# A change to a kernel

A Trainium2 kernel in raw Bass. Each change is traced through the code before it is run; then its result is given, and at the end why.

## The inputs

From the reference program:

~~~python
D_MODEL = 1024
BATCH = 1
SEQ = 512
DEPTH = 1
DEC_BATCH = 8
DEC_SEQ = 8
PAST_LEN = 1024
PAGE_SIZE = 128
N_ATT_HEADS = 16
ATT_HEAD_DIM = 64
N_KV_HEADS = 4
GQA = N_ATT_HEADS // N_KV_HEADS
ATT_WIDTH = N_ATT_HEADS * ATT_HEAD_DIM
KV_WIDTH = 2 * N_KV_HEADS * ATT_HEAD_DIM
BLK = 64
N_SEL = 16
WINDOW = 512
N_BRANCH = 3
Q_BLOCK = 128
N_BUCKETS = 32
MAX_DISTANCE = 128
SSD_HEADS = 16
SSD_HEAD_DIM = 64
SSD_INNER = SSD_HEADS * SSD_HEAD_DIM
SSD_GROUPS = 2
SSD_STATE = 128
CONV_W = 4
CONV_DIM = SSD_INNER + 2 * SSD_GROUPS * SSD_STATE
CHUNK = 128
D_MIX = ATT_WIDTH + SSD_INNER
D_FF = 2816
IN_SPLITS = (ATT_WIDTH, KV_WIDTH, KV_WIDTH, KV_WIDTH, N_BRANCH * N_ATT_HEADS, SSD_INNER, CONV_DIM, SSD_HEADS)
D_IN = ATT_WIDTH + 3 * KV_WIDTH + N_BRANCH * N_ATT_HEADS + SSD_INNER + CONV_DIM + SSD_HEADS
EPS = 1e-6
kernel_name = 'hymba_nsa_ssd_macaron_step'
~~~

The reference program's inputs, by name, type and shape:

~~~text
x_prompt: float32 [1, 512, 1024]
x_sample: float32 [8, 8, 1024]
cache_cmp_kv: float32 [1, 80, 128, 4, 2, 64]
cache_slc_kv: float32 [1, 80, 128, 4, 2, 64]
cache_win_kv: float32 [1, 8, 512, 4, 2, 64]
state_ssm: float32 [1, 8, 16, 64, 128]
state_conv: float32 [1, 8, 3, 1536]
page_table: int32 [8, 8]
rel_table: float32 [32, 16]
ffn1_pre: float32 [1, 1024]
ffn1_post: float32 [1, 1024]
ffn1_w_in: float32 [1, 1024, 5632]
ffn1_w_out: float32 [1, 2816, 1024]
mix_pre: float32 [1, 1024]
mix_post: float32 [1, 1024]
w_in: float32 [1, 1024, 5184]
w_out: float32 [1, 2048, 1024]
att_out_norm: float32 [1, 1024]
cmp_pe: float32 [1, 64, 2, 64]
w_cmp: float32 [1, 64, 2, 64, 64]
conv_w: float32 [1, 4, 1536]
conv_b: float32 [1, 1536]
dt_bias: float32 [1, 16]
a_log: float32 [1, 16]
d_skip: float32 [1, 16]
ssd_norm: float32 [1, 1024]
ffn2_pre: float32 [1, 1024]
ffn2_post: float32 [1, 1024]
ffn2_w_in: float32 [1, 1024, 5632]
ffn2_w_out: float32 [1, 2816, 1024]
~~~

## The kernel

This version passes the check below. Parts that the changes do not touch are left out, as marked.

~~~python
from contextlib import ExitStack
import numpy as np
import concourse.bass as bass
from concourse import mybir
F32 = mybir.dt.float32
I32 = mybir.dt.int32
F32R = mybir.dt.float32r
ALU = mybir.AluOpType
ACT = mybir.ActivationFunctionType
AXX = mybir.AxisListType.X
D_MODEL, SEQ, DEC_BATCH, DEC_SEQ, PAST_LEN, PAGE = 1024, 512, 8, 8, 1024, 128
N_HEADS, HD, N_KV, GQA = 16, 64, 4, 4
ATT_WIDTH, KV_WIDTH = 1024, 512
BLK, WINDOW, N_BUCKETS, MAX_DISTANCE = 64, 512, 32, 128
SSD_HEADS, SSD_GROUPS, SSD_STATE, CONV_W = 16, 2, 128, 4
SSD_INNER, CONV_DIM, D_MIX, D_FF, N_BRANCH = 1024, 1536, 2048, 2816, 3
# ... lines 17 to 20 left out
P = 128
NS = DEC_BATCH * DEC_SEQ
T = SEQ + NS
TILES = [(i * P, P) for i in range(SEQ // P)] + [(SEQ, NS)]
KD = D_MODEL // P
KF = D_FF // P
KC_XBC = CONV_DIM // P
PAGES = PAST_LEN // PAGE
ALL_PAGES = DEC_BATCH * PAGES
# ... lines 30 to 54 left out
def constants():
# ... lines 56 to 66 left out
    block = (2 * (order % PAGES) + order // PAGES).astype(np.float32)
    forced = (block == 0) | (block == 15)
    rows = np.zeros((P, 3, 16), np.float32)
# ... lines 70 to 73 left out
IDENT, TRI, ONES, BTRI, BONES, GROUP = range(6)
# ... lines 75 to 84 left out
        self.eng, self.sem, self.n, self.base, self.per = eng, sem, 0, None, 0
# ... lines 86 to 97 left out
def build(nc, io, out):
    with ExitStack() as ctx:
# ... lines 100 to 102 left out
        def sem(name, lasting=False):
            s = nc.alloc_semaphore(name)
            if not lasting:
                stage_sems.append(s)
            return s
# ... lines 108 to 111 left out
        xT = sb("xT", [P, KD, T])
# ... lines 113 to 131 left out
        PS = ctx.enter_context(nc.psum_tensor("PS", [P, 8, 512], F32))
        def at(o, *dims):
            n = int(np.prod(dims))
            assert o + n <= AW, (o, n)
            v = arena[:, o:o + n]
            if len(dims) == 1:
                return v
            names = "abcd"[:len(dims)]
            return v.rearrange("p (" + " ".join(names) + ") -> p " + " ".join(names),
                               **{c: d for c, d in zip(names[1:], dims[1:])})
        ident = sq6[:, IDENT, :]
        scr_r = nc.dram_tensor("scr_r", (N_HEADS, LEN_R), F32)
        scr_o = nc.dram_tensor("scr_o", (N_BRANCH, NS, ATT_WIDTH), F32)
        scr_t = nc.dram_tensor("scr_t", (N_HEADS, P, LEN_T), F32)
        scr_w = nc.dram_tensor("scr_w", (N_HEADS, LEN_W), F32)
        G1PRE, G1POST, GMPRE, GMPOST, GATT, GSSD, G2PRE, G2POST = range(8)
# ... lines 148 to 154 stand in the diff
            o = ALL_PAGES * 512 + P
            QD = 32
            wbd = [at(o + s * QD * P, QD, 2, 64) for s in range(2)]
            ck = at(o + 2 * QD * P, 2, N_KV, ALL_PAGES)
            s_z, s_t, s_k, s_pe, s_added, s_vc, mm, s_ck, ld_p = (
# ... lines 160 to 179 left out
            with nc.Block() as block:
# ... lines 181 to 203 left out
                def _(pool):
                    for s in range(2):
                        pool.memset(wbd[s][0:64, :, 1, :], 0.0).then_inc(s_z, 1)
                @block.scalar
                def _(act):
# ... lines 209 to 237 left out
                    act.activation(small[:, 2, :], small[:, 1, :], ACT.Exp).then_inc(s_ch, 1)
                    act.wait_ge(s_ch, 1)
# ... lines 240 to 245 stand in the diff
                            for half in range(2):
                                act.dma_start(wbd[q - 2][half * 64:half * 64 + 64, :, half, :],
                                              kh[:, QD * q:QD * q + QD, :]).then_inc(ld_w[q - 2], 16)
                @block.tensor
                def _(pe):
# ... lines 251 to 268 left out
                    for i, (t0, n) in enumerate(TILES):
                        for q in range(2):
# ... lines 271 to 274 left out
                            for j in range(4):
                                m = pe.transpose(PS[:, u % 2, j * P:j * P + n],
# ... lines 277 to 282 stand in the diff
                    for q in range(4):
                        pe.wait_ge(ld_w[q % 2], 32 * (q // 2 + 1))
                        for j in range(QD):
                            c, d = (QD * q + j) // 64, (QD * q + j) % 64
                            rhs = bass.AP(pg.tensor, pg.offset + c * 64 + d, [pg.ap[0], [P, NCOL]])
                            m = pe.matmul(PS[:, 2 + c, 0:NCOL], wbd[q % 2][:, j, :, :].rearrange("p a b -> p (a b)"), rhs,
                                          start=(d == 0), stop=(d == 63))
                        m.then_inc(mm, 1)
                    pe.wait_ge(s_ck, 2)
                    for h in range(N_KV):
                        m = pe.transpose(PS[0:ALL_PAGES, 6, h * P:(h + 1) * P], ck[:, 1, h, :], ident)
                    m.then_inc(s_t, 1)
                @block.vector
                def _(dve):
                    dve.memset(tabl[0:33, :], MASKED).then_inc(s_tab, 1)
# ... lines 298 to 311 left out
                    for i, (t0, n) in enumerate(TILES):
                        for q in range(2):
                            dve.wait_ge(s_mm, 4 + u)
                            dve.tensor_copy(xT[:, 4 * q:4 * q + 4, t0:t0 + n],
                                            PS[:, u % 2, :].rearrange("p (j n) -> p j n", j=4)[:, :, 0:n]).then_inc(s_ev, 1)
                            u += 1
                    dve.wait_ge(s_ev, 13)
# ... lines 319 to 324 stand in the diff
                        dve.wait_ge(s_added, c + 1)
                        dve.tensor_scalar(ck[:, c, :, :], PS[:, 2 + c, 0:N_KV * ALL_PAGES].rearrange("p (n h) -> p h n", h=N_KV),
                                          pe_c[:, c:c + 1], None, ALU.add).then_inc(s_ck, 1)
                    dve.wait_ge(s_t, 1)
                    dve.tensor_copy(vc_all[:, :, :].rearrange("n a (h e) -> n h a e", h=N_KV),
                                    PS[0:ALL_PAGES, 6, :].rearrange("n (h a e) -> n h a e", h=N_KV, a=2)).then_inc(s_vc, 1)
        class Split:
            def __init__(self, name, o, *dims):
                n = int(np.prod(dims))
                self.h, self.l = part(name + "_h", o, *dims, dt=F32R), part(name + "_l", o + n, *dims, dt=F32R)
                self.h_f32 = self.h.bitcast(F32)
        HALF = T // 2
# ... lines 337 to 347 left out
        class Norm:
# ... lines 349 to 351 left out
            def square(self, act, k):
                if k >= 3:
                    act.wait_ge(self.acc, k - 2)
                act.activation(sqr[:, k % 2, :] if k else sacc[:, :], self.src[:, k, :], ACT.Square,
                               scale=D_MODEL ** -0.5).then_inc(self.sq, 1)
            def add(self, dve, k):
                dve.wait_ge(self.sq, k + 1)
                if k > 1:
                    dve.wait_ge(self.acc, k - 1)
                dve.tensor_tensor(sacc[:, :], sacc[:, :], sqr[:, k % 2, :], ALU.add).then_inc(self.acc, 1)
            def total(self, pe):
                pe.wait_ge(self.acc, KD - 1)
                for half in range(2):
                    m = pe.matmul(PS[:, 6 + half, 0:HALF], sq6[:, ONES, :], sacc[:, half * HALF:(half + 1) * HALF], start=True, stop=True)
                m.then_inc(self.tot, 1)
            def take_root(self, act):
                act.wait_ge(self.tot, 1)
                act.activation(cut(rstd[:, :]), both(6), ACT.Sqrt, bias=eps_sb[:, 0:1]).then_inc(self.root, 1)
            def invert(self, dve):
# ... lines 371 to 377 stand in the diff
            land, s_h, s_l, mm = ([sem(f"{tag}_{n}{s}") for s in range(2)] for n in ("land", "wh", "wl", "mm"))
            done, ev, s_src_h, s_src, s_w, s_res = (sem(f"{tag}_{n}") for n in ("done", "ev", "xh", "xl", "scaled", "res"))
            nrm = Norm(tag + "_post", y)
            wv = w.rearrange("(k p) n -> p k n", p=P)
            with nc.Block() as block:
                @block.sync
                def _(sp):
                    for m in turns(sp, True, KD):
                        for s in range(2):
                            if not known(m):
                                sp.wait_ge(s_l[s], m)
                            sp.dma_start(raw[s], wv[:, s * kp:(s + 1) * kp, bass.ds(m * P, P)]).then_inc(land[s], 16)
                        if beside is not None:
                            beside(sp, m)
                @block.tensor
                def _(pe):
                    for i in turns(pe, True, KD // 2):
                        for c in range(2):
                            m = 2 * i + c
                            for s in range(2):
# ... lines 398 to 400 left out
                                for k in range(kp):
                                    if source is not None and known(m) and m == 0:
                                        pe.wait_ge(s_src, s * kp + k + 1)
# ... lines 404 to 409 stand in the diff
                        act.wait_ge(land[s], (m + 1) * 16)
                        if not (known(m) and m == 0):
                            act.wait_ge(mm[s], m)
                        act.copy(ws[s].h, raw[s]).then_inc(s_h[s], 1)
                    for s in range(2):
                        round_piece(s, 0)
                    if source is not None:
                        for k in range(kc):
                            act.copy(x.h[:, k, :], source[:, k, :]).then_inc(s_src_h, 1)
                    for m in range(KD):
                        if m + 1 < KD:
                            for s in range(2):
                                round_piece(s, m + 1)
# ... lines 423 to 428 stand in the diff
                        dve.wait_ge(s_h[s], m + 1)
# ... lines 430 to 446 left out
                    for k in range(KD):
                        dve.scalar_tensor_tensor(y[:, k, :], y[:, k, :], gT[:, 8 * gain + k:8 * gain + k + 1],
                                                 rstd[:, :], ALU.mult, ALU.mult).then_inc(s_w, 1)
                        if k:
                            dve.wait_ge(s_w, k)
                            dve.tensor_tensor(xT[:, k - 1, :], xT[:, k - 1, :], y[:, k - 1, :], ALU.add).then_inc(s_res, 1)
                    dve.wait_ge(s_w, KD)
                    dve.tensor_tensor(xT[:, KD - 1, :], xT[:, KD - 1, :], y[:, KD - 1, :], ALU.add).then_inc(s_res, 1)
        def copies(sp, m):
            sp.dma_start(scr_t.ap()[bass.ds(2 * m, 2), :, :], scr_r.ap()[bass.ds(2 * m, 2), FIRST_T:FIRST_T + LEN_T].unsqueeze(1)
# ... lines 457 to 463 stand in the diff
            ws = [Split(f"{tag}_w{side}", o + side * 2 * KD * P, KD, P) for side in range(2)]
            raw = [part(f"{tag}_raw{side}", o + (4 + side) * KD * P, KD, P) for side in range(2)]
            o += 6 * KD * P
            silu = [part(f"{tag}_silu{c}", o + c * T, T) for c in range(2)]
# ... lines 468 to 474 stand in the diff
                @block.sync
                def _(sp):
                    for c in turns(sp, True, KF):
                        for side in range(2):
                            if not known(c):
                                sp.wait_ge(s_l[side], c)
# ... lines 481 to 487 stand in the diff
                            for side in range(2):
                                pe.wait_ge(s_l[side], c + 1)
                                if side == 0 and not (known(c) and c < 2):
# ... lines 491 to 495 left out
                                m.then_inc(mm[side], 1)
                @block.scalar
                def _(act):
                    def round_piece(side, c):
                        act.wait_ge(land[side], (c + 1) * 16)
# ... lines 501 to 511 stand in the diff
                    for i in turns(act, False, KF // 2):
                        for j in range(2):
                            c = 2 * i + j
                            last = known(c) and c == KF - 1
# ... lines 516 to 524 left out
                def _(dve):
                    def rest_of_piece(side, c):
                        dve.wait_ge(s_h[side], c + 1)
                        dve.tensor_tensor(ws[side].l, raw[side], ws[side].h_f32, ALU.subtract).then_inc(s_l[side], 1)
# ... lines 529 to 538 stand in the diff
                        dve.scalar_tensor_tensor(xt[k % 3], xT[:, k, :], gT[:, 8 * pre + k:8 * pre + k + 1],
                                                 rstd[:, :], ALU.mult, ALU.mult).then_inc(s_x, 1)
# ... lines 541 to 544 left out
                    for i in turns(dve, False, KF // 2):
                        for j in range(2):
# ... lines 547 to 557 left out
                            dve.wait_ge(s_hh, c + 1)
                            row = bass.ds(c, 1)
# ... lines 560 to 566 stand in the diff
        O_NAT = O_Q + 8 * T
        O_SM = O_NAT + 3 * 5 * 512
        O_Z = O_SM + 5 * 64
# ... lines 570 to 579 stand in the diff
            raw = [part(f"mq_raw{s}", -(-O_END // 8) * 8 + s * KD * P, KD, P) for s in range(2)]
            land_q = [sem(f"mq_land_q{s}") for s in range(2)]
            def load_q(sp, pair, g):
# ... lines 583 to 589 stand in the diff
            s_sw, mm, ev, s_st, s_mm2, s_ev2 = (sem("mk_" + n) for n in ("sw", "mm", "ev", "st", "mm2", "ev2"))
            with nc.Block() as block:
                @block.sync
                def _(sp):
# ... lines 594 to 604 left out
                    for br in range(3):
# ... lines 606 to 611 left out
                        else:
                            for b in range(DEC_BATCH):
                                sp.dma_start(out["s_win_kv"][0, b, WINDOW - DEC_SEQ:WINDOW].rearrange("t h c d -> t (h c d)"),
                                               nat[b * 8:b * 8 + 8, 2, 4, :]).then_inc(s_out, 16)
# ... lines 616 to 622 stand in the diff
                        for k in range(KD):
                            m = pe.matmul(PS[0:n, 6, i * 64:(i + 1) * 64], xn[:, k, t0:t0 + n], smw[:, k, :],
# ... lines 625 to 627 left out
                    for br in range(3):
                        pe.wait_ge(land[br % 2], 16 * (br // 2 + 1))
                        for i, (t0, n) in enumerate(TILES):
                            if u >= 4:
                                pe.wait_ge(ev, u - 3)
                            for k in range(KD):
                                m = pe.matmul(PS[0:n, u % 4, :], xn[:, k, t0:t0 + n], kvw[br % 2][:, k, :],
                                              start=(k == 0), stop=(k == KD - 1))
                            m.then_inc(mm, 1)
                            u += 1
# ... lines 638 to 646 stand in the diff
                    for br in range(3):
                        for i, (t0, n) in enumerate(TILES):
                            act.wait_ge(mm, u + 1)
                            act.copy(nat[0:n, br, i, :], PS[0:n, u % 4, :]).then_inc(ev, 1)
# ... lines 651 to 658 stand in the diff
                                                 rstd[:, :], ALU.mult, ALU.mult).then_inc(s_xn, 1)
                    for k in range(KD):
# ... lines 661 to 666 left out
            land, s_h, s_l, mm, ev = ([sem(f"mq_{n}{s}") for s in range(2)] for n in ("land", "wh", "wl", "mm", "ev"))
# ... lines 668 to 671 left out
            with nc.Block() as block:
                @block.sync
                def _(sp):
                    with nc.allow_non_contiguous_dma(reason="rows of 256 bytes"):
                        with sp.Fori(1, GQA) as g:
                            for pair in range(2):
                                sp.wait_ge(s_l[pair], g)
                                load_q(sp, pair, g)
                    with sp.Fori(0, NC) as i:
                        for s in range(2):
                            sp.wait_ge(s_l[s], i + GQA)
                            sp.dma_start(raw[s], w_in[:, :, bass.ds(COL_Z + (2 * i + s) * P, P)]).then_inc(land[s], 16)
# ... lines 684 to 703 left out
                def _(act):
                    act.dma_start(stn, io["state_conv"].rearrange("a b w n -> (a b w) n")).then_inc(s_in, 16)
                    def round_piece(s, n, land_sem, value):
                        act.wait_ge(land_sem, value)
                        if not (known(n) and n == 0):
                            act.wait_ge(mm[s], n)
                        act.copy(ws[s].h, raw[s]).then_inc(s_h[s], 1)
# ... lines 711 to 755 left out
        def finish_out():
            ynat = at(0, 5, D_MODEL)
            mm, ev = sem("fo_mm"), sem("fo_ev")
# ... lines 759 to 771 left out
                def _(dve):
                    u = 0
                    for i, (t0, n) in enumerate(TILES):
                        for q in range(2):
                            dve.wait_ge(mm, u + 1)
                            dve.tensor_copy(ynat[0:n, i, 512 * q:512 * q + 512], PS[0:n, u % 4, :]).then_inc(ev, 1)
                            u += 1
                @block.sync
                def _(sp):
                    for i in range(5):
                        sp.wait_ge(ev, 2 * i + 2)
                        if i < 4:
                            sp.dma_start(out["y_prompt"][0, i * P:(i + 1) * P, :], ynat[:, i, :]).then_inc(s_out, 16)
                        else:
                            sp.dma_start(out["y_sample"].rearrange("b t d -> (b t) d"), ynat[0:NS, 4, :]).then_inc(s_out, 16)
                        outs[0] += 1
                    sp.wait_ge(s_out, 16 * outs[0])
        s_out = sem("outputs", True)
        outs = [0]
        def conv():
            cv = [at(O_END, XP), at(O_END + XP, XP)]
            last = at(O_END + 2 * XP, KC_XBC, 27)
            rows = at(O_OT + 8 * T, CONV_DIM)[0:27, :]
# ... lines 795 to 819 left out
                def _(act):
                    for k in range(KC_XBC):
                        act.wait_ge(s_cv, 8 * (k // 2) + 7 + k % 2)
                        c = cv[k % 2]
                        act.activation(uT[:, k, 0:SEQ], c[:, 0:SEQ], ACT.Silu)
                        act.activation(uT[:, k, SEQ:T].rearrange("p (b t) -> p b t", t=DEC_SEQ),
                                       c[:, XP_S:XP].rearrange("p (b r) -> p b r", r=XP_RUN)[:, :, 0:DEC_SEQ],
                                       ACT.Silu).then_inc(s_u, 1)
                    act.activation(zT[:, :, :], zT[:, :, :], ACT.Silu).then_inc(s_z, 1)
                @block.gpsimd
                def _(pool):
                    pool.tensor_copy(last[:, :, 0:PAD], xp[:, :, XP_S - PAD:XP_S]).then_inc(s_last, 1)
                    pool.tensor_copy(last[:, :, PAD:27].rearrange("p k (b w) -> p k b w", w=PAD),
                                     xp[:, :, XP_S:XP].rearrange("p k (b r) -> p k b r", r=XP_RUN)[:, :, :, DEC_SEQ:XP_RUN]
                                     ).then_inc(s_last, 1)
                @block.tensor
                def _(pe):
                    pe.wait_ge(s_last, 2)
                    for k in range(KC_XBC):
                        m = pe.transpose(PS[0:27, k // 4, (k % 4) * P:(k % 4 + 1) * P], last[:, k, :], ident)
                    m.then_inc(s_t, 1)
                @block.sync
                def _(sp):
                    sp.wait_ge(s_row, 3)
                    sp.dma_start(out["p_conv"].rearrange("a b w n -> (a b w) n"), rows[0:PAD, :]).then_inc(s_out, 16)
                    sp.dma_start(out["s_conv"].rearrange("a b w n -> (a b w) n"), rows[PAD:27, :]).then_inc(s_out, 16)
                    outs[0] += 2
                    sp.wait_ge(s_out, 16 * outs[0])
        def ssd():
# ... lines 849 to 873 left out
            with nc.Block() as block:
# ... lines 875 to 1011 left out
                def _(dve):
# ... lines 1013 to 1033 left out
                    for c, (t0, n) in enumerate(TILES):
# ... lines 1035 to 1103 left out
                        if not sample:
# ... lines 1105 to 1111 left out
                            for g in range(2):
                                sv = st[:, 8 * g:8 * g + 8, :].rearrange("p a b -> p (a b)")
                                dve.tensor_tensor(sv, sv, PS[:, 2 + g, :], ALU.add).then_inc(S["sup"], 1)
                    dve.wait_ge(S["pst"], 1)
                    dve.wait_ge(s_ho[0], 16 * ((DEC_BATCH + 2) // 3))
                    for g in range(2):
# ... lines 1118 to 1125 stand in the diff
                        dve.tensor_tensor(oT[:, 8 + k, :], oT[:, 8 + k, :], zT[:, k, :], ALU.mult).then_inc(s_g, 1)
                    for g in range(2):
                        dve.wait_ge(s_root, 2 * g + 2)
                        dve.reciprocal(gs[g], gs[g]).then_inc(s_r, 1)
# ... lines 1130 to 1146 left out
                def _(pe):
                    for k in range(8):
                        pe.wait_ge(s_sq, k + 1)
                        g = k // 4
                        pe.matmul(PS[:, 2 * g, :], sq6[:, ONES, :], sqr[:, k % 2, 0:SEQ], start=(k % 4 == 0), stop=(k % 4 == 3))
                        pe.matmul(PS[:, 2 * g + 1, 0:NS], sq6[:, ONES, :], sqr[:, k % 2, SEQ:T], start=(k % 4 == 0),
                                  stop=(k % 4 == 3)).then_inc(s_use, 1)
        O_ON = O_Z
        O_SG = O_ON + 5 * ATT_WIDTH
        O_KTN = O_SG + 5 * 48
        O_FREE = O_KTN + 256
        onat, sg, ktn = at(O_ON, 5, ATT_WIDTH), at(O_SG, 5, 48), at(O_KTN, 2, 2, NS)
        def kt_transposes(pe, bank, rows, row0=0):
            for h in range(N_KV):
                c0 = h * P - (HD if h % 2 else 0)
                m = pe.transpose(PS[:, bank, h * P:h * P + rows.shape[0]], rows[:, c0:c0 + P], ident[0:rows.shape[0], 0:rows.shape[0]])
            return m
# ... lines 1164 to 1166 left out
        def compress_prompt():
# ... lines 1168 to 1170 left out
            ckp = at(o, 2, N_KV, 4)
            kcp = at(o + 32, 2, 2, 8)
            vtmp = at(o + 64, P)
            vbd = at(o + 192, 16 * HD)
# ... lines 1175 to 1186 stand in the diff
                    eng.dma_start(vbd[8 * h + 4 * half:8 * h + 4 * half + 4, HD * h:HD * h + HD],
                                  vtmp[4 * (h // GQA):4 * (h // GQA) + 4, 64 * half:64 * half + 64]).then_inc(S["vb"], 16)
# ... lines 1189 to 1201 stand in the diff
                        for odd in range(2):
                            sp.dma_start(kcp[64 * odd:64 * odd + 64, :, odd, 4 * half:4 * half + 4],
                                         ckp[64 * half:64 * half + 64, 0, :, :].rearrange("p (a b) n -> p a b n", b=2)[:, :, odd, :]
                                         ).then_inc(S["kc"], 16)
                    sp.wait_ge(S["vt"], 1)
# ... lines 1207 to 1229 stand in the diff
                                          start=(d == 0), stop=(d == 63))
                        m.then_inc(S["mm"], 1)
                    pe.wait_ge(S["ck"], 2)
                    pe.transpose(PS[0:16, 2, 0:P], ckp[:, 1, :, :].rearrange("p a b -> p (a b)"), ident).then_inc(S["t"], 1)
                    pe.wait_ge(S["kc"], 64)
                    for i in range(4):
                        sv = PS[:, 3, i * P:(i + 1) * P].rearrange("p (a e g n) -> p a e g n", a=2, e=2, g=GQA)
                        for c in range(8):
# ... lines 1238 to 1243 stand in the diff
                        m = pe.transpose(PS[:, 2, i * P:(i + 1) * P], sc[:, i, :], ident)
                    m.then_inc(S["pt"], 1)
                    pe.wait_ge(S["ptc"], 1)
                    pe.wait_ge(S["vb"], 16 * 32)
                    banks = (0, 1, 6, 7)
                    for i in range(4):
                        for g in range(2):
                            u = 2 * i + g
                            if u >= 4:
                                pe.wait_ge(S["oc"], u - 3)
                            pe.matmul(PS[:, banks[u % 4], :], pT[:, i, :], vbd[:, 512 * g:512 * g + 512], start=True, stop=True
                                      ).then_inc(S["o"], 1)
# ... lines 1256 to 1275 stand in the diff
                    for u in range(8):
                        act.wait_ge(S["o"], u + 1)
                        act.copy(onat[:, u // 2, 512 * (u % 2):512 * (u % 2) + 512], PS[:, banks[u % 4], :]).then_inc(S["oc"], 1)
# ... lines 1279 to 1286 stand in the diff
                                          pe_c[:, c:c + 1], None, ALU.add).then_inc(S["ck"], 1)
                    dve.wait_ge(S["t"], 1)
                    dve.tensor_copy(vtmp[0:16, :], PS[0:16, 2, 0:P]).then_inc(S["vt"], 1)
                    dve.wait_ge(S["s"], 1)
                    rows = heads(sc[:, :, :])
# ... lines 1292 to 1305 left out
        def attend_prompt():
# ... lines 1307 to 1322 left out
            with nc.Block() as block:
                @block.sync
                def _(sp):
                    sp.wait_ge(s_tables, 16 * KD)
                    for g in range(GQA):
                        for kv in range(N_KV):
                            if g:
                                sp.wait_ge(S["x"], NU * (g - 1) + 8 * (kv + 1))
                            sp.dma_start(mh[:, kv, :], bass.AP(scr_t, (4 * kv + g) * P * LEN_T + P - 1, [[LEN_T - 1, P], [1, SEQ]])
                                         ).then_inc(s_mh[kv], 16)
                @block.tensor
                def _(pe):
                    with pe.Fori(0, GQA) as g:
                        base = g * NU
                        def scores(u):
                            kv, br, i = units[u]
# ... lines 1339 to 1343 left out
                        def values(u):
                            kv, br, i = units[u]
# ... lines 1346 to 1387 left out
                def _(dve):
                    dve.memset(spare, 0.0).then_inc(S["b"], 1)
                    with dve.Fori(0, GQA) as g:
# ... lines 1391 to 1395 left out
                        def invert(u):
                            dve.wait_ge(S["e"], base + u + 1)
                            dve.reciprocal(st[:, u % 8, 3:4], st[:, u % 8, 2:3]).then_inc(S["d1"], 1)
                        def finish(u):
                            kv, br, i = units[u]
# ... lines 1401 to 1408 left out
                        for u in range(NU):
                            kv, br, i = units[u]
# ... lines 1411 to 1426 left out
        def attend_sample():
            o = O_FREE
            qbd = at(o, DEC_BATCH, 2, P)
            kt = at(o + 2048, 2, PAST_LEN)
# ... lines 1431 to 1475 left out
                def _(pool):
                    pool.memset(qbd[:, :, :, :], 0.0).then_inc(S["z"], 1)
                    for b in range(DEC_BATCH):
                        pool.wait_ge(S["osc"], b + 1)
                        for br in range(3):
                            pool.dma_start(bass.AP(scr_o, (br * NS + b * DEC_SEQ) * ATT_WIDTH,
                                                   [[HD, N_HEADS], [ATT_WIDTH, DEC_SEQ], [1, HD]]), osb[:, br, :]).then_inc(S["og"], 16)
                    pool.wait_ge(S["og"], 16 * 3 * DEC_BATCH)
# ... lines 1484 to 1670 left out
        def attention_out():
# ... lines 1672 to 1675 left out
            with nc.Block() as block:
                @block.sync
                def _(sp):
                    sp.dma_start(og[0:NS, :, :, :].rearrange("p r h d -> p r (h d)"),
                                 scr_o.ap().rearrange("r t n -> t r n")).then_inc(S["ld"], 16)
# ... lines 1681 to 1706 left out
                def _(act):
                    for i, (t0, n) in enumerate(TILES):
                        if i == 4:
                            act.wait_ge(S["z"], 1)
                        act.activation(junk[0:n, :], onat[0:n, i, :], ACT.Square, scale=ATT_WIDTH ** -0.5,
                                       accum_out=st[0:n, i, 0:1]).then_inc(S["sq"], 1)
                        act.wait_ge(S["sq"], i + 1)
                        act.activation(st[0:n, i, 1:2], st[0:n, i, 0:1], ACT.Sqrt, bias=eps_sb[0:n, 0:1]).then_inc(S["rt"], 1)
                @block.tensor
                def _(pe):
                    u = 0
                    for i, (t0, n) in enumerate(TILES):
                        pe.wait_ge(S["n"], i + 1)
                        for q in range(2):
                            if u >= 4:
                                pe.wait_ge(S["c"], u - 3)
                            for j in range(4):
                                m = pe.transpose(PS[:, u % 4, j * P:j * P + n], onat[0:n, i, (4 * q + j) * P:(4 * q + j + 1) * P], ident[0:n, 0:n])
                            m.then_inc(S["t"], 1)
                            u += 1
        def mixer_out():
# ... lines 1728 to 1739 stand in the diff
        recycle_semaphores()
        compress_prompt()
# ... lines 1742 to 1749 stand in the diff
        'w_in', 'w_out', 'att_out_norm', 'cmp_pe', 'w_cmp', 'conv_w', 'conv_b', 'dt_bias', 'a_log', 'd_skip',
        'ssd_norm', 'ffn2_pre', 'ffn2_post', 'ffn2_w_in', 'ffn2_w_out']
# ... lines 1752 to 1756 left out
def kernel(**inputs):
# ... lines 1758 to 1762 left out
    arrays, io = {}, {}
# ... lines 1764 to 1767 left out
    for name, a in arrays.items():
        io[name[3:]] = nc.dram_tensor(name, a.shape, _mybir.dt.from_np(a.dtype), kind="ExternalInput").ap()
# ... lines 1770 to 1773 left out
~~~

## The check

Each version is built for the chip and then run in the instruction-level simulator with its race detector on. The run must end, and the outputs must be finite and agree with the reference within bounds. A version can fail by a data race, a semaphore race, a deadlock, NaN or inf, wrong values, a read of memory that it has not written, or a refusal by the build. The simulator fills memory that was never written with NaN and refuses most reads of bytes that still belong to an earlier tile.

## Change 1, to the kernel above

~~~diff
--- before.py
+++ after.py
@@ -148,7 +148,7 @@
         def halves(v):
             return v[:, 0:SEQ], v[:, SEQ:T]
         s_tables = sem("tables", True)
-        def setup():
+        def setup(nrm):
             FIRST = 18
             assert FIRST * 512 >= 8800
             pg = at(0, ALL_PAGES * 512 + P)
@@ -240,6 +240,9 @@
                     act.mul(small[:, 2, :], small[:, 2, :], -1.0).then_inc(s_ch, 1)
                     act.wait_ge(s_ch, 2)
                     act.wait_ge(s_scr, 32)
+                    for k in range(KD):
+                        nrm.square(act, k)
+                    nrm.take_root(act)
                     with nc.allow_non_contiguous_dma(reason="rows of 256 bytes"):
                         for q in range(2, 4):
                             act.wait_ge(mm, q - 1)
@@ -277,6 +280,7 @@
                                                   xnat[0:n, i, (4 * q + j) * P:(4 * q + j + 1) * P], ident[0:n, 0:n])
                             m.then_inc(s_mm, 1)
                             u += 1
+                    nrm.total(pe)
                     pe.wait_ge(ld_p, 16 * ALL_PAGES)
                     pe.wait_ge(s_pe, 32)
                     NCOL = N_KV * ALL_PAGES + 1
@@ -319,6 +323,8 @@
                     for w in (G1POST, G2POST):
                         dve.wait_ge(s_dch, 2)
                         dve.tensor_scalar(gT[:, 8 * w:8 * w + 8], gT[:, 8 * w:8 * w + 8], 0.5, None, ALU.mult).then_inc(s_ev, 1)
+                    for k in range(1, KD):
+                        nrm.add(dve, k)
                     for c in range(2):
                         dve.wait_ge(mm, 2 * c + 2)
                         dve.tensor_copy(pe_c[:, c:c + 1], PS[:, 2 + c, N_KV * ALL_PAGES:N_KV * ALL_PAGES + 1]).then_inc(s_added, 1)
@@ -371,7 +377,7 @@
                 dve.wait_ge(self.root, 1)
                 dve.reciprocal(rstd[:, :], rstd[:, :]).then_inc(self.r, 1)
                 dve.wait_ge(self.r, 1)
-        def project_out(tag, w, kc, x, y, o_round, o_raw, gain, source=None, beside=None):
+        def project_out(tag, w, kc, x, y, o_round, o_raw, gain, source=None, follow=None, beside=None):
             kp = kc // 2
             raw = [part(f"{tag}_raw{s}", o_raw + s * kp * P, kp, P) for s in range(2)]
             ws = [Split(f"{tag}_w{s}", o_round + 2 * s * kp * P, kp, P) for s in range(2)]
@@ -404,6 +410,8 @@
                                     last = product(pe, 2 * c, ws[s], k, x, s * kp + k, s == 0 and k == 0, s == 1 and k == kp - 1)
                                 last.then_inc(mm[s], 1)
                     nrm.total(pe)
+                    if follow is not None:
+                        follow.total(pe)
                 @block.scalar
                 def _(act):
                     def round_piece(s, m):
@@ -423,6 +431,16 @@
                         act.wait_ge(ev, m + 1)
                         nrm.square(act, m)
                     nrm.take_root(act)
+                    if follow is not None:
+                        for k in range(KD):
+                            act.wait_ge(s_res, k + 1)
+                            follow.square(act, k)
+                        follow.take_root(act)
+                @block.gpsimd
+                def _(pool):
+                    if follow is not None:
+                        for k in range(1, KD):
+                            follow.add(pool, k)
                 @block.vector
                 def _(dve):
                     def rest_of_piece(s, m):
@@ -457,7 +475,7 @@
                          .to_broadcast([2, P, LEN_T])).then_inc(s_tables, 16)
             sp.dma_start(out["s_win_kv"][0, bass.ds(m, 1), 0:WINDOW - DEC_SEQ].rearrange("b t h c d -> b t (h c d)"),
                          io["cache_win_kv"][0, bass.ds(m, 1), DEC_SEQ:WINDOW].rearrange("b t h c d -> b t (h c d)")).then_inc(s_out, 16)
-        def ffn(tag, w_in, w_out, pre, post, beside=None):
+        def ffn(tag, w_in, w_out, pre, post, nrm, follow=None, beside=None):
             x = Split(tag + "_x", 0, KD, T)
             h = Split(tag + "_h", 2 * KD * T, KF, T)
             o = 2 * KD * T + 2 * KF * T
@@ -468,7 +486,6 @@
             tmp = [part(f"{tag}_prod{c}", o + (2 + c) * T, T) for c in range(2)]
             land, s_h, s_l, mm = ([sem(f"{tag}_{n}{s}") for s in range(2)] for n in ("land", "wh", "wl", "mm"))
             s_silu, s_prod, s_hh, s_hl, s_x, s_xh, s_xl = (sem(f"{tag}_{n}") for n in ("silu", "prod", "hh", "hl", "x", "xh", "xl"))
-            nrm = Norm(tag + "_pre", xT)
             wv = w_in.rearrange("(k p) n -> p k n", p=P)
             xt = silu + [tmp[0]]
             with nc.Block() as block:
@@ -481,7 +498,6 @@
                             sp.dma_start(raw[side], wv[:, :, bass.ds(c * P + side * D_FF, P)]).then_inc(land[side], 16)
                 @block.tensor
                 def _(pe):
-                    nrm.total(pe)
                     for i in turns(pe, True, KF // 2):
                         for j in range(2):
                             c = 2 * i + j
@@ -501,11 +517,8 @@
                         if not (known(c) and c == 0):
                             act.wait_ge(mm[side], c)
                         act.copy(ws[side].h, raw[side]).then_inc(s_h[side], 1)
-                    for k in range(KD):
-                        nrm.square(act, k)
-                    round_piece(0, 0)
-                    nrm.take_root(act)
-                    round_piece(1, 0)
+                    for side in range(2):
+                        round_piece(side, 0)
                     for k in range(KD):
                         act.wait_ge(s_x, k + 1)
                         act.copy(x.h[:, k, :], xt[k % 3]).then_inc(s_xh, 1)
@@ -529,10 +542,8 @@
                     def rest_of_x(k):
                         dve.wait_ge(s_xh, k + 1)
                         dve.tensor_tensor(x.l[:, k, :], xt[k % 3], x.h_f32[:, k, :], ALU.subtract).then_inc(s_xl, 1)
-                    for k in range(1, KD):
-                        nrm.add(dve, k)
+                    nrm.invert(dve)
                     rest_of_piece(0, 0)
-                    nrm.invert(dve)
                     for k in range(KD):
                         if k >= 3:
                             dve.wait_ge(s_xl, k - 2)
@@ -560,7 +571,7 @@
                             dve.tensor_tensor(h.l[:, row, :].rearrange("p a n -> p (a n)"), tmp[j],
                                               h.h_f32[:, row, :].rearrange("p a n -> p (a n)"), ALU.subtract).then_inc(s_hl, 1)
             kp = KF // 2
-            project_out(tag + "_out", w_out, KF, h, at(o - 6 * KD * P, KD, T), 0, o - 6 * KD * P + KD * T, post, beside=beside)
+            project_out(tag + "_out", w_out, KF, h, at(o - 6 * KD * P, KD, T), 0, o - 6 * KD * P + KD * T, post, follow=follow, beside=beside)
             assert 4 * kp * P <= 2 * KD * T
         O_OT = 0
         O_Q = O_OT + 16 * T
@@ -570,10 +581,20 @@
         O_U = O_Z + 8 * T
         O_XP = O_U + KC_XBC * T
         O_END = O_XP + KC_XBC * XP
+        O_FREE_CMP = O_Z + 5 * ATT_WIDTH + 5 * 48 + 256 + 2 * 2 * SEQ + 2368
         oT, qT, nat, gdt = part("mixed", O_OT, 16, T), at(O_Q, 8, T), at(O_NAT, 3, 5, 512), at(O_SM, 5, 64)
         zT, uT, xp = at(O_Z, 8, T), at(O_U, KC_XBC, T), at(O_XP, KC_XBC, XP)
         w_in = io["w_in"].rearrange("a k n -> (a k) n").rearrange("(k p) n -> p k n", p=P)
-        def mixer_in():
+        QDP = 32
+        wc = [at(O_FREE_CMP + s * QDP * P, QDP, 2, HD) for s in range(2)]
+        s_cmp_w = [sem(f"cmp_w{s}", True) for s in range(2)]
+        s_cmp_z = [sem(f"cmp_z{s}", True) for s in range(2)]
+        def load_cmp(sp, q):
+            w = io["w_cmp"].rearrange("a l c d e -> (a l) (c d) e")
+            with nc.allow_non_contiguous_dma(reason="rows of 256 bytes"):
+                for half in range(2):
+                    sp.dma_start(wc[q % 2][64 * half:64 * half + 64, :, half, :], w[:, QDP * q:QDP * q + QDP, :]).then_inc(s_cmp_w[q % 2], 16)
+        def mixer_in(nrm):
             xn = part("mk_xn_rows", O_U, KD, T)
             kvw = [at(O_XP, KD, 512), at(O_Z, KD, 512)]
             smw = at(O_U + KD * T, KD, 64)
@@ -583,7 +604,6 @@
                 for e in range(2):
                     sp.dma_start(raw[pair][:, :, 64 * e:64 * e + 64],
                                  w_in[:, :, bass.ds((8 * pair + 4 * e + g) * 64, 64)]).then_inc(land_q[pair], 16)
-            nrm = Norm("mix_pre", xT)
             xh = Split("mk_x", O_OT, KD, T)
             s_xn, s_h, s_xl = sem("mk_xn"), sem("mk_xh"), sem("mk_xl")
             land = [sem(f"mk_w{s}") for s in range(2)]
@@ -616,7 +636,6 @@
                     outs[0] += 3 + 2 + 8 + DEC_BATCH
                 @block.tensor
                 def _(pe):
-                    nrm.total(pe)
                     pe.wait_ge(s_xn, KD)
                     pe.wait_ge(s_sw, 32)
                     for i, (t0, n) in enumerate(TILES):
@@ -638,9 +657,6 @@
                 @block.scalar
                 def _(act):
                     for k in range(KD):
-                        nrm.square(act, k)
-                    nrm.take_root(act)
-                    for k in range(KD):
                         act.wait_ge(s_xn, k + 1)
                         act.copy(xh.h[:, k, :], xn[:, k, :]).then_inc(s_h, 1)
                     u = 0
@@ -651,8 +667,6 @@
                             u += 1
                 @block.vector
                 def _(dve):
-                    for k in range(1, KD):
-                        nrm.add(dve, k)
                     nrm.invert(dve)
                     for k in range(KD):
                         dve.scalar_tensor_tensor(xn[:, k, :], xT[:, k, :], gT[:, 8 * GMPRE + k:8 * GMPRE + k + 1],
@@ -1118,8 +1132,18 @@
                         dve.tensor_copy(h0[0][:, 4 * g:4 * g + 4, :].rearrange("p a b -> p (a b)"), PS[:, 4 + g, :]).then_inc(S["psc"], 1)
         def ssd_gate_norm():
             s_g, s_sq, s_use, s_root, s_r, s_f = (sem("sn_" + n) for n in ("g", "sq", "use", "root", "r", "f"))
-            gs = [at(O_XP, T), at(O_XP + T, T)]
+            gs = [at(O_END, T), at(O_END + T, T)]
             with nc.Block() as block:
+                @block.gpsimd
+                def _(pool):
+                    for s in range(2):
+                        pool.memset(wc[s][0:64, :, 1, :], 0.0).then_inc(s_cmp_z[s], 1)
+                        pool.memset(wc[s][64:P, :, 0, :], 0.0).then_inc(s_cmp_z[s], 1)
+                @block.sync
+                def _(sp):
+                    for q in range(2):
+                        sp.wait_ge(s_cmp_z[q], 2)
+                        load_cmp(sp, q)
                 @block.vector
                 def _(dve):
                     for k in range(8):
@@ -1175,12 +1199,8 @@
             sc = at(o + 1216, 4, P)
             mx = at(o + 1728, 2, 4 * N_HEADS)
             pT = at(o + 1856, 4, P)
-            QD = 32
-            wc = [at(o + 2368 + s * QD * P, QD, 2, HD) for s in range(2)]
-            wl = [sem(f"pc_w{s}") for s in range(2)]
-            names = ("mm", "ck", "kc", "t", "vt", "z", "zw", "vb", "kt", "ktc", "s", "x", "e", "p", "pt", "ptc", "o", "oc", "dch", "sg")
+            names = ("mm", "ck", "kc", "t", "vt", "z", "vb", "kt", "ktc", "s", "x", "e", "p", "pt", "ptc", "o", "oc", "dch", "sg")
             S = {n: sem("pc_" + n) for n in names}
-            w = io["w_cmp"].rearrange("a l c d e -> (a l) (c d) e")
             heads = lambda v: v.rearrange("p i (h n) -> p (i h) n", n=8)
             def spread(eng, half):
                 for h in range(N_HEADS):
@@ -1189,13 +1209,9 @@
             with nc.Block() as block:
                 @block.sync
                 def _(sp):
-                    sp.wait_ge(S["zw"], 4)
-                    with nc.allow_non_contiguous_dma(reason="rows of 256 bytes"):
-                        for q in range(4):
-                            if q >= 2:
-                                sp.wait_ge(S["mm"], q - 1)
-                            for half in range(2):
-                                sp.dma_start(wc[q % 2][64 * half:64 * half + 64, :, half, :], w[:, QD * q:QD * q + QD, :]).then_inc(wl[q % 2], 16)
+                    for q in range(2, 4):
+                        sp.wait_ge(S["mm"], q - 1)
+                        load_cmp(sp, q)
                     sp.wait_ge(S["z"], 2)
                     sp.wait_ge(S["ck"], 1)
                     for half in range(2):
@@ -1207,23 +1223,14 @@
                     spread(sp, 0)
                 @block.gpsimd
                 def _(pool):
-                    for s in range(2):
-                        pool.memset(wc[s][0:64, :, 1, :], 0.0).then_inc(S["zw"], 1)
                     pool.memset(kcp[:, :, :, :], 0.0).then_inc(S["z"], 1)
                     pool.memset(vbd, 0.0).then_inc(S["z"], 1)
                 @block.tensor
                 def _(pe):
-                    u = 0
-                    for br in range(2):
-                        for i, (t0, n) in enumerate(TILES):
-                            if u >= 2:
-                                pe.wait_ge(S["ktc"], 2 * (u - 1))
-                            kt_transposes(pe, 4 + u % 2, nat[0:n, 1 + br, i, :]).then_inc(S["kt"], 1)
-                            u += 1
                     for q in range(4):
-                        pe.wait_ge(wl[q % 2], 32 * (q // 2 + 1))
-                        for j in range(QD):
-                            c, d = (QD * q + j) // 64, (QD * q + j) % 64
+                        pe.wait_ge(s_cmp_w[q % 2], 32 * (q // 2 + 1))
+                        for j in range(QDP):
+                            c, d = (QDP * q + j) // 64, (QDP * q + j) % 64
                             base = nat[:, 0, 0:4, :]
                             rhs = bass.AP(base.tensor, base.offset + c * 64 + d, [base.ap[0], [P, 16]])
                             m = pe.matmul(PS[:, c, 0:16], wc[q % 2][:, j, :, :].rearrange("p a b -> p (a b)"), rhs,
@@ -1238,6 +1245,13 @@
                             m = pe.matmul(sv[:, c // GQA, :, c % GQA, :], qT[:, c, i * P:(i + 1) * P], kcp[:, c // GQA, :, :],
                                           start=True, stop=True)
                     m.then_inc(S["s"], 1)
+                    u = 0
+                    for br in range(2):
+                        for i, (t0, n) in enumerate(TILES):
+                            if u >= 2:
+                                pe.wait_ge(S["ktc"], 2 * (u - 1))
+                            kt_transposes(pe, 4 + u % 2, nat[0:n, 1 + br, i, :]).then_inc(S["kt"], 1)
+                            u += 1
                     pe.wait_ge(S["vt"], 1)
                     pe.wait_ge(S["p"], 1)
                     for i in range(4):
@@ -1256,20 +1270,21 @@
                 @block.scalar
                 def _(act):
                     act.activation(sg[:, :, :], gdt[:, :, 0:48], ACT.Sigmoid).then_inc(S["sg"], 1)
+                    act.wait_ge(S["z"], 2)
+                    act.wait_ge(S["vt"], 1)
+                    spread(act, 1)
                     u = 0
                     for br in range(2):
                         for i, (t0, n) in enumerate(TILES):
+                            if u == 5:
+                                act.wait_ge(S["x"], 1)
+                                act.activation(sc[:, :, :], sc[:, :, :], ACT.Exp).then_inc(S["e"], 1)
                             act.wait_ge(S["kt"], u + 1)
                             lo, hi = kt_halves(4 + u % 2, n)
                             dst = ktp[:, br, :, t0:t0 + n] if i < 4 else ktn[:, br, :, :]
                             act.copy(dst[0:64], lo).then_inc(S["ktc"], 1)
                             act.copy(dst[64:P], hi).then_inc(S["ktc"], 1)
                             u += 1
-                    act.wait_ge(S["z"], 2)
-                    act.wait_ge(S["vt"], 1)
-                    spread(act, 1)
-                    act.wait_ge(S["x"], 1)
-                    act.activation(sc[:, :, :], sc[:, :, :], ACT.Exp).then_inc(S["e"], 1)
                     act.wait_ge(S["pt"], 1)
                     act.copy(pT[:, :, :].rearrange("p i n -> p (i n)"), PS[:, 2, :]).then_inc(S["ptc"], 1)
                     banks = (0, 1, 6, 7)
@@ -1279,8 +1294,6 @@
                 @block.vector
                 def _(dve):
                     ch = Chain(dve, S["dch"])
-                    for s in range(2):
-                        dve.memset(wc[s][64:P, :, 0, :], 0.0).then_inc(S["zw"], 1)
                     for c in range(2):
                         dve.wait_ge(S["mm"], 2 * c + 2)
                         dve.tensor_scalar(ckp[:, c, :, :], PS[:, c, 0:16].rearrange("p (n h) -> p h n", h=N_KV),
@@ -1728,12 +1741,15 @@
             x = Split("mo_x", O_Q, D_MIX // P, T)
             o = O_Q + 2 * (D_MIX // P) * T
             kp = D_MIX // P // 2
+            nrm = Norm("f2_pre", xT)
             project_out("mo", io["w_out"].rearrange("a k n -> (a k) n"), D_MIX // P, x, at(o, KD, T), o + KD * T,
-                        o + KD * T + 4 * kp * P, GMPOST, source=oT)
-        setup()
+                        o + KD * T + 4 * kp * P, GMPOST, source=oT, follow=nrm)
+            return nrm
+        f1_norm, mix_norm = Norm("f1_pre", xT), Norm("mix_pre", xT)
+        setup(f1_norm)
         ffn("f1", io["ffn1_w_in"].rearrange("a k n -> (a k) n"), io["ffn1_w_out"].rearrange("a k n -> (a k) n"), G1PRE, G1POST,
-            beside=copies)
-        mixer_in()
+            f1_norm, follow=mix_norm, beside=copies)
+        mixer_in(mix_norm)
         conv()
         ssd()
         ssd_gate_norm()
@@ -1742,8 +1758,9 @@
         attend_prompt()
         attend_sample()
         attention_out()
-        mixer_out()
-        ffn("f2", io["ffn2_w_in"].rearrange("a k n -> (a k) n"), io["ffn2_w_out"].rearrange("a k n -> (a k) n"), G2PRE, G2POST)
+        f2_norm = mixer_out()
+        ffn("f2", io["ffn2_w_in"].rearrange("a k n -> (a k) n"), io["ffn2_w_out"].rearrange("a k n -> (a k) n"), G2PRE, G2POST,
+            f2_norm)
         finish_out()
 _INS = ['x_prompt', 'x_sample', 'cache_cmp_kv', 'cache_slc_kv', 'cache_win_kv', 'state_ssm', 'state_conv',
         'page_table', 'rel_table', 'ffn1_pre', 'ffn1_post', 'ffn1_w_in', 'ffn1_w_out', 'mix_pre', 'mix_post',
~~~

### Trace

1. Hunks in order.
 - `setup(nrm)`: ACT gains eight squares of `xT` and a root; PE gains `nrm.total` (banks 6, 7); DVE gains seven adds. Buffers `sqr`, `sacc`, `rstd`; semaphores sq, acc, tot, root.
 - `project_out(follow)`: a second norm, squares and root on ACT, adds on GpSimd, total on PE.
 - `ffn`, `mixer_in`: the norm arrives as an argument; only `invert` stays.
 - New `wc`, `s_cmp_w`, `s_cmp_z`, `load_cmp` before `mixer_in`.
 - `ssd_gate_norm`: `gs` moves to `O_END`; GpSimd zeroes `wc`; SP loads q = 0, 1.
 - `compress_prompt`: loads only q = 2, 3; K transposes move after the scores; ACT's spread and Exp are reordered; zw and wl go.
 - Call sites: `f1_norm`, `mix_norm`, `f2_norm`.

2. `project_out`, order of the two norms. Does `follow` overwrite banks 6, 7 or `sacc` too early? `follow.total` waits `follow.acc` >= 7, from GpSimd adds, from squares that wait `s_res` k+1. `s_res` comes after the scaling by `rstd`, which follows `invert`, which waits the first norm's root. The first Sqrt has therefore read banks 6, 7. The first total's read of `sacc` is finished by `tot`. Closed.

3. `follow` counts: square 0 writes `sacc`, 1 and 2 write `sqr` slots 1 and 0. Square 3 waits acc >= 1, which is add 1 done with slot 1; square 7 waits acc >= 5. Add 1 waits sq >= 2; add 7 waits sq >= 8 and acc >= 6. Total waits 7. `follow.take_root` rewrites `rstd` after `s_res` 8, so every scaling is finished. The GpSimd operands are SBUF fp32, which is legal; both engines' partitions match and each add waits for the previous one.

4. `ffn` and `mixer_in`: the removed totals, adds and roots all have a producer in the earlier block. `invert` still waits root 1 and r 1 on the same Norm object. These norms are made before `setup`; the printed recycle comes after `ssd_gate_norm`, and `f2_norm` is made after it. Closed on the printed lines.

5. Placement of `wc`. With T = 576, `O_U` = O_Z + 4608 and `O_XP` = O_Z + 11520. `O_FREE_CMP` = O_Z + 5120 + 240 + 256 + 2048 + 2368 = O_Z + 10032. Two slots of 4096 end at O_Z + 18224. `O_END` is `O_XP` + 12 × `XP`; with SEQ columns alone 12 × 512 = 6144 gives O_Z + 17664, and the exact `XP` is left out. With pad 3 and eight runs of 11, `XP` = 603 and `O_END` = O_Z + 18756, above 18224. The moved `gs` then misses `wc`, while at `O_XP` it would have been hit. `zT` ends at O_Z + 4608. `conv` already used `O_END + 2 * XP`, so space exists.

6. `wc` traffic. Each `s_cmp_z[s]` reaches 2 from GpSimd before SP loads. Load q = 0 gives `s_cmp_w[0]` 32, q = 1 gives `s_cmp_w[1]` 32. In `compress_prompt`, q = 2 waits mm 1 and brings slot 0 to 64; q = 3 waits mm 2. PE waits 32, 32, 64, 64. The semaphores are lasting, so the recycle leaves them. Closed.

7. `compress_prompt` cycle check. PE: products, bank 2 transpose, scores, then ten K transposes in banks 4, 5. ACT spreads after vt; at u = 5 it waits x, which DVE raises after s, already issued by PE before the K loop. PE at u = 7 waits ktc 12, u = 5 copied after Exp. PE then waits p, from DVE after e. No cycle; vb still gets 32 DMAs. Bank 2 is rewritten only after vt.

8. `setup`, liveness. ACT squares, DVE adds, PE total, ACT root, then ACT issues loads q = 2, 3. PE does q = 0, 1 after total. Nothing in the chain needs those products earlier. No hang.

9. `setup`, who orders `xT` for ACT? `xT` is written by DVE: `dve.tensor_copy(xT[:, 4 * q:4 * q + 4, t0:t0 + n], ...).then_inc(s_ev, 1)`, ten times, with `dve.wait_ge(s_ev, 13)` after the last. Square 0 reads `xT[:, 0, :]`, all five token tiles, so it needs the copy of tile 4, q = 0. `square` waits only for k >= 3, on acc. The printed ACT waits ahead are `s_ch` 1, `s_ch` 2 and `s_scr` 32. `s_ch` is raised by ACT's own operations. Nothing printed ties `s_scr` to s_ev 12 or 13. In `ffn` the block boundary had separated copies from squares; here both are in one block. ACT lines 209 to 237 are left out and might hold such a wait, but no added line has one. By contrast `follow` received an explicit `s_res` wait. DVE's adds come after the s_ev 13 wait, but that does not hold squares 0 to 2, which need no add. On the printed lines this is an unordered read against DVE's writes.

10. `setup`, banks 6 and 7. `take_root` reads `both(6)` on ACT and raises root, which nobody in this block awaits. PE later writes `PS[0:ALL_PAGES, 6, ...]` after `s_ck` 2. Back along the chain: s_ck from DVE after s_added, after mm 4, after PE's q = 3, after `ld_w[1]` 64, from a DMA that ACT issues after the Sqrt. Does that issue prove the Sqrt finished reading bank 6? The PSUM page of the Trainium skill says the sequencer waits for earlier engine instructions only to be dispatched, not completed. The waits in between, mm 1 and mm 2, come from PE and do not depend on the Sqrt. So bank 6 is read by ACT and written by PE with no completion edge. The 64 products make the clash unlikely in time, but a detector following order edges would see it. The same skill page names two engines in one bank and quadrant as a collision.

11. Weighing. The other hunks close. `setup` leaves two gaps: `xT` read by ACT without a wait for DVE's copies, met first, and the bank 6 reuse without a wait on root. The first could be closed by an unseen ACT wait; the second stands on printed lines unless the detector counts queue order as completion. Both are accesses that nothing orders. The forecast is a data race.

Verdict before the run: it fails with a data race (chance of passing: 27 in 100).

### Result

The version failed with a data race.

~~~text
PsumBankConflict: PSUM bank conflict (core 0): PE WRITE(PS) and the earlier Activation READ(PS) both use PSUM bank 6, partitions 0-31, and nothing orders them: the earlier instruction is Activation instruction #65 and engine PE is only synchronized with Activation instructions through #64.
Prior Instruction I-255 : ACT Activation wait:S[f1_pre_tot]>=1 out=[dt.float32@norm_rows_set:[[2304, 128], [1, 576]]] in=[dt.float32@PS_set+3072:[[4096, 128], [512, 2], [1, 288]], dt.float32@eps_sb_set:[[1, 128], [1, 1]], 1, 0] func=ActivationFunctionType.Sqrt  update:S[f1_pre_root]++1
Current Instruction I-493 :  PE Matmult wait:S[cp_ck]>=2 out=[dt.float32@PS_set+3072:[[4096, 64], [1, 128]]] in=[dt.float32@sq6_set:[[768, 128], [1, 128]], dt.float32@arena_set+41344:[[43600, 128], [1, 64]]] start_tensor_calc=True stop_tensor_calc=True is_transpose=True tile_size=(128, 64) tile_position=(0, 0) 
~~~

## Trying a fix

Step 10 found it: Activation instruction #65 is `take_root`'s Sqrt (I-255) reading bank 6; I-493 is PE's transpose into it after `cp_ck` >= 2. PE's knowledge stops at #64. PE must wait for `f1_pre_root`, raised when the Sqrt completes, right before that write.

~~~diff
--- before.py
+++ after.py
@@ -293,4 +293,5 @@
                                           start=(d == 0), stop=(d == 63))
                         m.then_inc(mm, 1)
+                    pe.wait_ge(nrm.root, 1)
                     pe.wait_ge(s_ck, 2)
                     for h in range(N_KV):
~~~

The root count reaches 1 only when the Sqrt has finished reading banks 6 and 7, so the transposes become ordered after it. The Sqrt needs only `nrm.total`, earlier on PE, so no cycle forms; `invert` still finds the same count of 1. The squares' read of `xT` drew no message, so a left-out wait likely orders it. The main risk is a fault hidden in later stages, such as the new place of `wc`. Chance of passing: 79 in 100.

The patched version passed the check.

The run confirms that the wait on `root` closes the bank 6 pair, and the check reported no second fault; the patched version was not run on a chip. The patch cures the fault and gives up only the overlap of the four transposes with the Sqrt. ACT could instead wait for `root` before it issues the loads. That a left-out wait orders the squares' read of `xT` remains a guess.

## Why change 1 failed

The deciding rule is the detector's: accesses by two engines to one PSUM bank and quadrant, with nothing ordering them, are a bank conflict; by the PSUM page in the Trainium skill, two engines there at once raise an error and can return wrong data. Before the change no norm ran in `setup`, so on the printed lines bank 6 had no ACT reader there. Nothing printed forbids the overlap on a chip, though the long product chain between makes it unlikely; not run.

The trace in hindsight. The forecast was right; step 10 decided it, naming the Sqrt, bank 6 and the missing wait on root. Step 11 ranked another fault first: "`xT` read by ACT without a wait for DVE's copies, met first". No such fault was reported. The patched version keeps the square code unchanged and passed, so an ordering wait is likely in the omitted lines, ACT's own or those that feed `s_scr`; step 9 allowed for one in lines 209 to 237. Step 11's "Both are accesses that nothing orders" was therefore wrong for `xT`; it holds for bank 6. Step 5 took `XP` = 603 without the line that sets it, and said so; the pad of 3 and the runs of 11 can be read from `conv`. Step 6 relied on the unseen body of recycling.

To carry over. When a norm or other reader of fixed PSUM banks is moved into an existing block, list every access by another engine to those banks and quadrants in that block, and find for each later one an order that starts from the reader's completion, by a direct wait, through a chain of waits, or from an explicit drain on the reader's engine; a DMA issued after the reader on the same engine, with no wait for that completion and no explicit drain in between, does not supply one.
